# A change to a kernel

A Trainium2 kernel in Tile. Each change is traced through the code before it is run; then its result is given, and at the end why.

## The inputs

From the reference program:

~~~python
D_MODEL = 1024
BATCH = 1
SEQ = 256
DEPTH = 4
N_MIXERS = 3
HEAD_DIM = 64
PLE_DIM = 256
D_FF = 4 * D_MODEL
NORM_EPS = 1e-6
NEG_INF = -1e30
Q_BLOCK = 128
REL_BUCKETS = 32
REL_MAX_DIST = 128
REL_HEADS = D_MODEL // HEAD_DIM
DA_HEADS = D_MODEL // (2 * HEAD_DIM)
DA_IN = 3 * D_MODEL
NSA_HEADS = D_MODEL // HEAD_DIM
NSA_KV_GROUPS = 4
NSA_GROUP_SIZE = NSA_HEADS // NSA_KV_GROUPS
NSA_CMP_LEN = 32
NSA_CMP_STRIDE = 16
NSA_CMP_HIDDEN = 256
NSA_SEL_LEN = 64
NSA_TOP_N = 16
NSA_WINDOW = 512
NSA_Q_CHUNK = 64
NSA_FORCE_SCORE = 1e4
NSA_KV_DIM = NSA_KV_GROUPS * HEAD_DIM
NSA_IN = NSA_HEADS * HEAD_DIM + 6 * NSA_KV_DIM + 3 * NSA_HEADS
FOX_HEADS = D_MODEL // HEAD_DIM
FOX_IN = 3 * D_MODEL + FOX_HEADS
N_DA = (DEPTH + 2) // 3
N_NSA = (DEPTH + 1) // 3
N_FOX = DEPTH // 3
kernel_name = 'hybrid_diff_nsa_fox_trunk'
_drawn_inputs = setup_inputs
def setup_inputs(seed: int = 0) -> dict:
    key = jax.random.key(seed)
    ks = list(jax.random.split(key, 24))
    def nrm(i, shape, scale):
        return jax.random.normal(ks[i], shape, jnp.float32) * scale
    D = D_MODEL
    return {
        'x': nrm(0, (BATCH, SEQ, D), 1.0),
        'p': nrm(1, (DEPTH, BATCH, SEQ, PLE_DIM), 1.0),
        'rel_bias': nrm(2, (REL_BUCKETS, REL_HEADS), 0.5),
        'norm_g': 1.0 + nrm(3, (DEPTH, 4, D), 0.02),
        'mlp_w1': nrm(4, (DEPTH, D, D_FF), D ** -0.5),
        'mlp_w2': nrm(5, (DEPTH, D_FF, D), D_FF ** -0.5),
        'ple_w': nrm(6, (DEPTH, PLE_DIM, D), PLE_DIM ** -0.5),
        'ple_gate_w': nrm(7, (DEPTH, D, D), D ** -0.5),
        'da_w_in': nrm(8, (N_DA, D, DA_IN), D ** -0.5),
        'da_lambda': nrm(9, (N_DA, 4, HEAD_DIM), 0.1),
        'da_subln': 1.0 + nrm(10, (N_DA, 2 * HEAD_DIM), 0.02),
        'da_w_out': nrm(11, (N_DA, D, D), D ** -0.5),
        'nsa_w_in': nrm(12, (N_NSA, D, NSA_IN), D ** -0.5),
        'nsa_cmp_pe': nrm(13, (N_NSA, 2, NSA_CMP_LEN, HEAD_DIM), 0.1),
        'nsa_cmp_w1': nrm(14, (N_NSA, 2, NSA_CMP_LEN * HEAD_DIM, NSA_CMP_HIDDEN), (NSA_CMP_LEN * HEAD_DIM) ** -0.5),
        'nsa_cmp_w2': nrm(15, (N_NSA, 2, NSA_CMP_HIDDEN, HEAD_DIM), NSA_CMP_HIDDEN ** -0.5),
        'nsa_w_out': nrm(16, (N_NSA, D, D), D ** -0.5),
        'fox_w_in': nrm(17, (N_FOX, D, FOX_IN), D ** -0.5),
        'fox_b_f': 3.0 + nrm(18, (N_FOX, FOX_HEADS), 1.0),
        'fox_w_out': nrm(19, (N_FOX, D, D), D ** -0.5),
    }
def setup_inputs(seed=0):
    import zlib
    import numpy as np
    out = dict(_drawn_inputs(seed))
    spreads = {}
    factors = {}
    for name, (base, spread) in spreads.items():
        noise = np.random.default_rng([zlib.crc32(name.encode()), seed]).standard_normal(out[name].shape)
        drawn = base * np.exp(spread * noise) if base else spread * noise
        out[name] = __import__('jax').numpy.asarray(drawn.astype(out[name].dtype))
    for name, factor in factors.items():
        out[name] = (out[name] * factor).astype(out[name].dtype)
    return out
~~~

## The kernel

This version passes the check below. Parts that the changes do not touch are left out, as marked.

~~~python
import math
from contextlib import ExitStack
import numpy as np
import concourse.bass as bass
import concourse.tile as tile
from concourse import mybir
from concourse.masks import make_identity
from concourse._compat import with_exitstack
F32 = mybir.dt.float32
F32R = mybir.dt.float32r
BF16 = mybir.dt.bfloat16
AF = mybir.ActivationFunctionType
ALU = mybir.AluOpType
AX = mybir.AxisListType
P = 128
D = 1024
S = 256
DEPTH = 4
KD = D // P
HD = 64
NH = 16
FF = 4096
PLE = 256
EPS = 1e-6
BIG = 1.0e30
NCMP = 15
SKEW = 384
# ... lines 28 to 47 left out
class Trunk:
    def __init__(self, ctx, tc, a):
        self.tc, self.nc, self.a = tc, tc.nc, a
        self.sb = ctx.enter_context(tc.tile_pool(name="sb", bufs=1))
        self.ps = ctx.enter_context(tc.tile_pool(name="ps", bufs=1, space=bass.MemoryType.PSUM))
        self.dr = ctx.enter_context(tc.tile_pool(name="dr", bufs=1, space=bass.MemoryType.DRAM))
        self.n = 0
    def t(self, shape, tag, bufs=1, dt=F32):
        self.n += 1
        return self.sb.tile(shape, dt, tag=tag, bufs=bufs, name=f"{tag}_{self.n}")
    def acc(self):
        self.n += 1
        return self.ps.tile([P, 2, 512], F32, tag="acc", bufs=2, name=f"acc_{self.n}")
    def wk(self):
        self.n += 1
        return self.ps.tile([P, 512], F32, tag="wk", bufs=2, name=f"wk_{self.n}")
    def pj(self):
        self.n += 1
        return self.ps.tile([P, 512], F32, tag="pj", bufs=2, name=f"pj_{self.n}")
    def big(self, dt=F32R):
        return self.t([P, KD, S], "big", 4, dt)
    def s4(self, shape, dt=F32):
        return self.t(shape, "s4", 8, dt)
    def m2(self, shape, dt=F32):
        return self.t(shape, "m2", 5, dt)
    def small(self, shape):
        return self.t(shape, "small", 24)
    def mid(self, shape):
        return self.t(shape, "mid", 7)
    def raw(self, src, shape):
        w = self.t([P] + shape, "raw", 3)
        dst = w if len(shape) == 2 else w.rearrange("p (k g) r d -> p k (g r d)", g=2)
        self.nc.sync.dma_start(dst, src)
        return w
    def split(self, w, shape):
        wh = self.t([P] + shape, "wh", 4, F32R)
        wl = self.t([P] + shape, "wl", 4, F32R)
        self.nc.scalar.activation(wh, w, AF.Copy)
        self.nc.vector.tensor_tensor(wl, w, wh.bitcast(F32), op=ALU.subtract)
        return wh, wl
    def unit(self, src, shape):
        return self.split(self.raw(src, shape), shape)
    def three(self, out, lh, ll, rh, rl, first, last):
        mm = self.nc.tensor.matmul
        mm(out, lh, rh, start=first, stop=False)
        mm(out, lh, rl, start=False, stop=False)
        mm(out, ll, rh, start=False, stop=last)
    def rows(self, src, k0):
        return src[k0 * P : (k0 + 2) * P, :].rearrange("(c p) n -> p c n", p=P)
    def rms(self, src, n_over_cols=1.0 / 32.0):
        nc = self.nc
        junk = self.m2([P, D], BF16)
        ms = self.small([P, 1])
        nc.scalar.activation(junk, src, AF.Square, scale=n_over_cols, accum_out=ms)
        return self.rpow(ms, 1)
# ... lines 103 to 109 left out
    def g_row(self, i, k):
        g = self.t([P, D], "g", 2)
        self.nc.gpsimd.dma_start(g, self.a["norm_g"][i, k : k + 1, :].to_broadcast([P, D]))
        return g
    def transpose_split(self, src, hi, lo, t, scale=None, n=KD, c0=0):
        nc = self.nc
        for b in range(0, n, 4):
            m = min(4, n - b)
            pt = self.wk()
            for c in range(m):
                nc.tensor.transpose(pt[:, c * P : (c + 1) * P], src[:, (b + c) * P : (b + c + 1) * P], self.ident)
            pv = pt[:, : m * P].rearrange("p (c q) -> p c q", q=P)
            oh = hi[:, c0 + b : c0 + b + m, t * P : (t + 1) * P]
            ol = lo[:, c0 + b : c0 + b + m, t * P : (t + 1) * P]
            if scale is None:
                nc.scalar.activation(oh, pv, AF.Copy)
                nc.vector.tensor_tensor(ol, pv, oh.bitcast(F32), op=ALU.subtract)
            else:
                nc.scalar.activation(oh, pv, AF.Copy, scale=scale)
                nc.vector.scalar_tensor_tensor(ol, pv, scale, oh.bitcast(F32), op0=ALU.mult, op1=ALU.subtract)
    def prenorm(self, t, g, hT):
        x = self.x[t]
        r = self.rms(x)
        xn = self.s4([P, D])
        self.nc.vector.scalar_tensor_tensor(xn, x, r, g, op0=ALU.mult, op1=ALU.mult)
        self.transpose_split(xn, hT[0], hT[1], t)
    def postnorm(self, t, y, g):
        nc = self.nc
        x = self.x[t]
        yv = y.rearrange("p a b -> p (a b)")
        r = self.rms(yv)
        d = self.s4([P, D])
        nc.vector.scalar_tensor_tensor(d, yv, r, g, op0=ALU.mult, op1=ALU.mult)
        nc.vector.tensor_tensor(x, x, d, op=ALU.add)
    def lin_a(self, src, aT, done):
        units = [self.unit(self.rows(src, 2 * u), [2, D]) for u in range(4)]
        for t in range(2):
            y = self.acc()
            for u in range(4):
                self.mul_a(y, aT, t, 2 * u, units[u], u == 0, u == 3)
            done(t, y)
    def mul_a(self, y, aT, t, c0, w, first, last):
        ts = slice(t * P, (t + 1) * P)
        for k in range(2):
            for n in range(2):
                ns = slice(n * 512, (n + 1) * 512)
                self.three(
                    y[:, n, :], aT[0][:, c0 + k, ts], aT[1][:, c0 + k, ts],
                    w[0][:, k, ns], w[1][:, k, ns], first and k == 0, last and k == 1,
                )
    def lin_b(self, src, c0, hT):
        w = self.unit(src[:, c0 : c0 + 256].rearrange("(c p) n -> p c n", p=P), [KD, 256])
        o = self.pj()
        for b in range(2):
            for k in range(KD):
                bs = slice(b * P, (b + 1) * P)
                self.three(
                    o[:, b * S : (b + 1) * S], w[0][:, k, bs], w[1][:, k, bs],
                    hT[0][:, k, :], hT[1][:, k, :], k == 0, k == KD - 1,
                )
        return o
    def consts(self, layers):
        nc, a = self.nc, self.a
        self.ident = self.t([P, P], "ident")
        make_identity(nc, self.ident)
        self.nhalf = self.t([P, 16], "nhalf")
        nc.gpsimd.memset(self.nhalf, -0.5)
        cc = self.t([P, 2 * P + 1], "cc")
        nc.gpsimd.dma_start(cc, a["consts"])
        self.triu, self.tri_big, self.cmp_row = cc[:, 0:P], cc[:, P : 2 * P], cc[:, 2 * P : 2 * P + 1]
        self.ones = self.t([P, P], "ones")
        nc.gpsimd.memset(self.ones, 1.0)
        oh = self.t([33, 2, 512], "nb", 2)
        nc.gpsimd.dma_start(oh, a["buckets"])
        tab = self.t([33, NH], "tab")
        nc.gpsimd.memset(tab, BIG)
        nc.gpsimd.dma_start(tab[0:32, :], a["rel_bias"])
        pr = self.wk()
        nc.tensor.matmul(pr[:NH, :], tab, oh[:, 0, :], start=True, stop=True)
        rs = self.m2([NH, 512])
        nc.vector.tensor_copy(rs, pr[:NH, :])
        row = self.dr.tile([NH, 512], F32, tag="row", name="row")
        nc.gpsimd.dma_start(row, rs)
        self.skew = self.dr.tile([NH, P, SKEW], F32, tag="skew", name="skew")
        for h in range(NH):
            src = bass.AP(tensor=row.tensor, offset=row.offset + h * 512, ap=[[0, P], [1, SKEW]])
            nc.gpsimd.dma_start(self.skew[h], src)
        if 1 in layers:
            self.ncb = ncb = self.t([P, 2, NH, NCMP], "ncb")
            for t in range(2):
                pb = self.wk()
                for n in range(NCMP):
                    u0 = P * t - 16 * n - 31 + 256
                    nc.tensor.matmul(pb[:, n * NH : (n + 1) * NH], oh[:, 1, u0 : u0 + P], tab, start=True, stop=True)
                nc.vector.tensor_copy(ncb[:, t, :, :], pb[:, : NCMP * NH].rearrange("p (n h) -> p h n", h=NH))
    def bias_load(self, h0):
        nb = self.t([P, 4, S], "nb", 2)
        k = self.skew
        src = bass.AP(
            tensor=k.tensor, offset=k.offset + h0 * P * SKEW + 127,
            ap=[[SKEW - 1, P], [P * SKEW, 4], [1, S]],
        )
        self.nc.gpsimd.dma_start(nb, src)
        return nb
    def soft(self, e, sc, n, bias):
# ... lines 215 to 223 left out
        return s
    def evac(self, dst, o, scale=1.0):
        self.nc.scalar.activation(dst.rearrange("p a b -> p (a b)"), o, AF.Copy, scale=scale)
    def v_proj(self, src, hT):
        vs = []
        def done(t, y):
            v = self.s4([P, D])
            self.nc.scalar.activation(v, y.rearrange("p a b -> p (a b)"), AF.Copy)
            vs.append(v)
        self.lin_a(src, hT, done)
        return vs
    def diff(self, i, ia, hT):
        nc, a = self.nc, self.a
        w_in = a["da_w_in"][ia]
        lam_init = 0.8 - 0.6 * math.exp(-0.3 * i)
        lf = self.mid([P, 4, HD])
# ... lines 240 to 244 left out
        ll = self.mid([P, HD])
# ... lines 246 to 249 left out
        nc.scalar.activation(le, ld, AF.Exp)
        nlam = self.small([P, 1])
        nc.vector.scalar_tensor_tensor(nlam, le[:, 1:2], -lam_init, le[:, 0:1], op0=ALU.add, op1=ALU.subtract)
        vs = self.v_proj(w_in[:, 2 * D : 3 * D], hT)
        oT = (self.big(), self.big())
        def item(u, t, q, k, shared):
            if t == 0:
                shared["nb"] = self.bias_load(4 * u)
# ... lines 258 to 309 left out
    def pipeline(self, items):
        live = []
        for it in items:
            live.append(it)
            live = [g for g in live if next(g, self) is not self]
        while live:
            live = [g for g in live if next(g, self) is not self]
    def heads(self, w_in, hT, item):
        def items():
            qk = {}
            def project(u):
                qk[u] = self.s4([P, 2, 2, S])
                self.evac(qk[u][:, 0], self.lin_b(w_in, 256 * u, hT), -0.125)
                self.evac(qk[u][:, 1], self.lin_b(w_in, D + 256 * u, hT))
            project(0)
            for u in range(4):
                if u < 3:
                    project(u + 1)
                shared = {}
                for t in range(2):
                    yield item(u, t, qk[u][:, 0], qk[u][:, 1], shared)
        self.pipeline(items())
    def fox(self, i, hT):
        nc, a = self.nc, self.a
        w_in = a["fox_w_in"][0]
        wf = self.m2([P, KD, NH])
        nc.gpsimd.dma_start(wf, w_in[:, 3 * D :].rearrange("(c p) n -> p c n", p=P))
        bf = self.small([P, NH])
        nc.gpsimd.dma_start(bf, a["fox_b_f"][0].unsqueeze(0).to_broadcast([P, NH]))
        vs = self.v_proj(w_in[:, 2 * D : 3 * D], hT)
        pf = self.wk()
        lf = self.small([P, 2, NH])
        for t in range(2):
            ts = slice(t * P, (t + 1) * P)
# ... lines 344 to 354 left out
        nc.scalar.activation(ze, za, AF.Exp, scale=-1.0)
        zl = self.small([P, 2, NH])
        nc.scalar.activation(zl, ze, AF.Ln, bias=1.0)
        nc.vector.scalar_tensor_tensor(lf, z, 0.0, zl, op0=ALU.min, op1=ALU.subtract)
        pc = self.wk()
        nc.tensor.matmul(pc[:NH, 0:P], lf[:, 0, :], self.triu, start=True, stop=True)
        nc.tensor.matmul(pc[:NH, P:S], lf[:, 0, :], self.ones, start=True, stop=False)
        nc.tensor.matmul(pc[:NH, P:S], lf[:, 1, :], self.triu, start=False, stop=True)
        cs = self.mid([NH, S])
        nc.vector.tensor_copy(cs, pc[:NH, :S])
        crow = self.dr.tile([NH, S], F32, tag="crow", name="crow")
        nc.gpsimd.dma_start(crow, cs)
        oT = (self.big(), self.big())
        def item(u, t, q, k, shared):
            if t == 0:
                c1 = shared["c1"] = self.t([P, 4, S], "nb", 2)
                src = bass.AP(tensor=crow.tensor, offset=crow.offset + 4 * u * S, ap=[[0, P], [1, 4 * S]])
                nc.gpsimd.dma_start(c1.rearrange("p a b -> p (a b)"), src)
                tri = self.tri_big.unsqueeze(1).to_broadcast([P, 4, P])
                cb = self.m2([P, 4, P])
                nc.vector.tensor_tensor(cb, c1[:, :, 0:P], tri, op=ALU.add)
                nc.vector.tensor_tensor(c1[:, :, P:S], c1[:, :, P:S], tri, op=ALU.add)
            else:
# ... lines 378 to 406 left out
        return oT
    def split_out(self, o, oT, c0, n, t):
        oh, ol = [z[:, c0 : c0 + n, t * P : (t + 1) * P] for z in oT]
        self.nc.scalar.activation(oh, o, AF.Copy)
        self.nc.vector.tensor_tensor(ol, o, oh.bitcast(F32), op=ALU.subtract)
    def compress(self, kind, kT, kc):
# ... lines 413 to 415 left out
        pp = self.wk()
# ... lines 417 to 423 left out
        blk = self.s4([P, 16, 4, NCMP])
        for g in range(4):
            st = k2[:, g, 0:1]
            src = bass.AP(tensor=st.tensor, offset=st.offset, ap=[st.ap[0], [2, 16], [16, NCMP]])
            nc.vector.tensor_tensor(blk[:, :, g, :], src, peT.unsqueeze(2).to_broadcast([P, 16, NCMP]), op=ALU.add)
        ph = self.wk()
        w1 = a["nsa_cmp_w1"][0, kind].rearrange("(j p) c -> p j c", p=P)
        nb = 4 * NCMP
        ws = [self.raw(w1[:, 8 * u : 8 * u + 8, :], [8, 256]) for u in range(2)]
        for c in range(2):
            for j in range(16):
                nc.tensor.matmul(
                    ph[:, c * nb : (c + 1) * nb], ws[j // 8][:, j % 8, c * P : (c + 1) * P], blk[:, j, :, :].rearrange("p g n -> p (g n)"),
                    start=j == 0, stop=j == 15,
                )
        x = self.mid([P, 2 * nb])
        nc.vector.tensor_copy(x, ph[:, : 2 * nb])
        u = self.mid([P, 2 * nb])
        nc.vector.tensor_tensor(u, x, x, op=ALU.mult)
        nc.vector.tensor_scalar(u, u, 0.044715, 1.0, op0=ALU.mult, op1=ALU.add)
        nc.vector.tensor_tensor(u, u, x, op=ALU.mult)
        nc.scalar.activation(u, u, AF.Exp, scale=-2.0 * math.sqrt(2.0 / math.pi))
# ... lines 446 to 454 left out
        w2 = self.mid([P, 2, 2, HD])
# ... lines 456 to 471 left out
    def nsa(self, i, hT):
        nc, a = self.nc, self.a
        w_in = a["nsa_w_in"][0]
        C0 = NH * HD
        wg = self.m2([P, KD, 48])
        nc.gpsimd.dma_start(wg, w_in[:, C0 + 1536 : C0 + 1584].rearrange("(c p) n -> p c n", p=P))
        ncb = self.ncb
        va = self.s4([P, 2, 2, 256])
        vs = [va[:, 0], va[:, 1]]
        vw = [self.unit(w_in[:, C0 + c : C0 + c + 256].rearrange("(c p) n -> p c n", p=P), [KD, 256]) for c in (768, 1280)]
        pg = self.acc()[:, 0, :]
        for t in range(2):
            ts = slice(t * P, (t + 1) * P)
            pv = self.pj()
            for z in range(2):
                for k in range(KD):
                    self.three(pv[:, z * 256 : (z + 1) * 256], hT[0][:, k, ts], hT[1][:, k, ts], vw[z][0][:, k, :], vw[z][1][:, k, :], k == 0, k == KD - 1)
            nc.scalar.activation(vs[t].rearrange("p a b -> p (a b)"), pv, AF.Copy)
            for k in range(KD):
                for z in range(2):
                    nc.tensor.matmul(
                        pg[:, t * 48 : (t + 1) * 48], hT[z][:, k, ts].bitcast(F32), wg[:, k, :],
                        start=k == 0 and z == 0, stop=k == KD - 1 and z == 1,
                    )
        gate = self.t([P, 2, NH, 3], "gate")
        gv = gate.rearrange("p t h z -> p (t h z)")
        nc.scalar.activation(gv, pg[:, :96], AF.Exp, scale=-1.0)
        nc.vector.tensor_scalar(gv, gv, 1.0, None, op0=ALU.add)
        nc.vector.reciprocal(gv, gv)
        nc.vector.tensor_scalar(gate[:, 0, :, 0], gate[:, 0, :, 0], self.cmp_row, None, op0=ALU.mult)
        kcT = self.mid([P, P])
        vcd = self.mid([P, 4, HD])
        for kind, kc in ((0, kcT), (1, vcd)):
            kT = self.m2([P, 2, S])
            self.evac(kT, self.lin_b(w_in, C0 + 256 * kind, hT))
            self.compress(kind, kT, kc)
        ksw = self.s4([P, 2, 2, S])
        for z, c in ((0, 512), (1, 1024)):
            o = self.lin_b(w_in, C0 + c, hT)
            nc.scalar.activation(ksw[:, :, z, :], o.rearrange("p (a b) -> p a b", a=2), AF.Copy)
        oT = (self.big(), self.big())
        def q_pair(ap):
            src = w_in[:, 512 * ap : 512 * ap + 512].rearrange("(c p) n -> p c n", p=P)
            us = []
            for u in range(2):
                w = self.raw(src[:, 4 * u : 4 * u + 4, :], [8, 4, HD])
                us.append(self.split(w.rearrange("p k r d -> p r k d"), [4, 8, HD]))
            qt = self.s4([P, 4, S])
            for r2 in range(2):
                o = self.pj()
                for rr in range(2):
                    r = 2 * r2 + rr
                    for k in range(KD):
                        w = us[k // 4]
                        st = [z[:, r, 2 * (k % 4) : 2 * (k % 4) + 2, :].rearrange("p g d -> p (g d)") for z in w]
                        self.three(o[:, rr * S : (rr + 1) * S], st[0], st[1], hT[0][:, k, :], hT[1][:, k, :], k == 0, k == KD - 1)
                nc.scalar.activation(qt[:, 2 * r2 : 2 * r2 + 2, :].rearrange("p a b -> p (a b)"), o, AF.Copy, scale=-0.125)
            return qt
        def cmp_soft(ap, t, qt):
            qs = slice(t * P, (t + 1) * P)
            v = self.mid([P, 8, NCMP])
            for g2 in range(2):
                g = 2 * ap + g2
                hs = slice(g2 * HD, (g2 + 1) * HD)
                sc = self.wk()
                for r in range(4):
                    nc.tensor.matmul(sc[:, r * NCMP : (r + 1) * NCMP], qt[hs, r, qs], kcT[hs, 32 * g : 32 * g + NCMP], start=True, stop=True)
                nc.vector.tensor_tensor(
                    v[:, 4 * g2 : 4 * g2 + 4, :], sc[:, : 4 * NCMP].rearrange("p (h n) -> p h n", h=4), ncb[:, t, 4 * g : 4 * g + 4, :], op=ALU.add,
                )
            m = self.small([P, 8])
            nc.vector.tensor_reduce(m, v, axis=AX.X, op=ALU.min)
            nc.vector.tensor_tensor(v, v, m.unsqueeze(2).to_broadcast([P, 8, NCMP]), op=ALU.subtract)
            nc.scalar.activation(v, v, AF.Exp, scale=-1.0)
            s = self.small([P, 8])
            nc.vector.tensor_reduce(s, v, axis=AX.X, op=ALU.add)
            nc.vector.reciprocal(s, s)
            nc.vector.tensor_tensor(s, s, gate[:, t, 8 * ap : 8 * ap + 8, 0], op=ALU.mult)
            pc = self.mid([P, 4, 2, 32])
            nc.gpsimd.memset(pc, 0.0)
            for g2 in range(2):
                nc.vector.tensor_tensor(
                    pc[:, :, g2, 0:NCMP], v[:, 4 * g2 : 4 * g2 + 4, :], s[:, 4 * g2 : 4 * g2 + 4].unsqueeze(2).to_broadcast([P, 4, NCMP]), op=ALU.mult,
                )
            pt = self.wk()
            for r in range(4):
                nc.tensor.transpose(pt[0:HD, r * P : (r + 1) * P], pc[:, r, :, :].rearrange("p g n -> p (g n)"), self.ident)
            pcT = self.m2([P, 4, P])
            g0 = ap * HD
            nc.scalar.activation(pcT[g0 : g0 + HD].rearrange("p a b -> p (a b)"), pt[0:HD, :], AF.Copy)
            return pcT[g0 : g0 + HD]
        def item(ap, t, g2, rp, qt, nb, pcT):
            nk = t + 1
            w = nk * P
# ... lines 566 to 578 left out
            for rr in range(2):
# ... lines 580 to 596 left out
                nc.tensor.matmul(ov, vcd[rows, g, :], pcT[:, r, :], start=False, stop=True)
            self.split_out(po[:, :P].unsqueeze(1), oT, 2 * g + rp, 1, t)
        def items():
            qt = {0: q_pair(0)}
            for ap in range(2):
                if ap == 0:
                    qt[1] = q_pair(1)
                nbs = [self.bias_load(8 * ap + 4 * g2) for g2 in range(2)]
                for t in range(2):
                    pcT = cmp_soft(ap, t, qt[ap])
                    for g2 in range(2):
                        for rp in range(2):
                            yield item(ap, t, g2, rp, qt[ap], nbs[g2], pcT)
        self.pipeline(items())
        return oT
    def mlp(self, i, hT, done):
        nc, a = self.nc, self.a
        w1, w2 = a["mlp_w1"][i], a["mlp_w2"][i]
        NG = FF // 512
        ys = [None, None]
        def up(gi):
            h = (self.s4([P, 4, S], F32R), self.s4([P, 4, S], F32R))
            for b in range(2):
                o = self.lin_b(w1, 512 * gi + 256 * b, hT)
                z = self.m2([P, 512])
                nc.scalar.activation(z, o, AF.Relu)
                q = self.m2([P, 512])
                nc.vector.tensor_tensor(q, z, z, op=ALU.mult)
                hv = [v[:, 2 * b : 2 * b + 2, :].rearrange("p a b -> p (a b)") for v in h]
                nc.scalar.activation(hv[0], q, AF.Copy)
                nc.vector.tensor_tensor(hv[1], q, hv[0].bitcast(F32), op=ALU.subtract)
            return h
        def up_tok(gis):
            h, w = {}, {}
            for gi in gis:
                h[gi] = (self.s4([P, 4, S], F32R), self.s4([P, 4, S], F32R))
                w[gi] = [self.unit(w1[:, 512 * gi + 256 * b : 512 * gi + 256 * b + 256].rearrange("(c p) n -> p c n", p=P), [KD, 256]) for b in range(2)]
            for t in range(2):
                ts = slice(t * P, (t + 1) * P)
                for gi in gis:
                    o = self.pj()
                    for b in range(2):
                        for k in range(KD):
                            self.three(o[:, b * 256 : (b + 1) * 256], hT[0][:, k, ts], hT[1][:, k, ts], w[gi][b][0][:, k, :], w[gi][b][1][:, k, :], k == 0, k == KD - 1)
                    z = self.m2([P, 512])
                    nc.scalar.activation(z, o, AF.Relu)
                    nc.vector.tensor_tensor(z, z, z, op=ALU.mult)
                    self.transpose_split(z, h[gi][0], h[gi][1], t, n=4)
            return h
        def down(gs):
            for gi, h in gs:
                ws[gi] = [self.unit(self.rows(w2, 4 * gi + 2 * u), [2, D]) for u in range(2)]
            for t in range(2):
                if ys[t] is None:
                    ys[t] = self.acc()
                for gi, h in gs:
                    for u in range(2):
                        self.mul_a(ys[t], h, t, 2 * u, ws[gi][u], gi == 0 and u == 0, gi == NG - 1 and u == 1)
                if gs[-1][0] == NG - 1:
                    done(t, ys[t])
        ws = {}
        hs = up_tok((0, 1))
        for gi in range(2, NG):
            down([(gi - 2, hs.pop(gi - 2))])
            hs[gi] = up(gi)
        down([(NG - 2, hs.pop(NG - 2)), (NG - 1, hs.pop(NG - 1))])
    def ple_proj(self, i):
        nc, a = self.nc, self.a
        w = self.unit(self.rows(a["ple_w"][i], 0), [2, D])
        pT = (self.t([P, 2, S], "pT", 2, F32R), self.t([P, 2, S], "pT", 2, F32R))
        pps = []
        pin = self.t([P, 2, PLE], "pin", 1)
        nc.gpsimd.dma_start(pin, a["p"][i, 0].rearrange("(t p) n -> p t n", p=P))
        for t in range(2):
            self.transpose_split(pin[:, t, :], pT[0], pT[1], t, n=2)
        for t in range(2):
            pp = self.s4([P, D])
            for n in range(2):
                y = self.pj()
                ns = slice(n * 512, (n + 1) * 512)
                for k in range(2):
                    ts = slice(t * P, (t + 1) * P)
                    self.three(y, pT[0][:, k, ts], pT[1][:, k, ts], w[0][:, k, ns], w[1][:, k, ns], k == 0, k == 1)
                nc.scalar.activation(pp[:, ns], y, AF.Copy)
            pps.append(pp)
        return pps
    def ple_gate(self, i, xT, pps, done):
        nc = self.nc
        def fin(t, y):
            s = self.s4([P, D])
            nc.scalar.activation(s, y.rearrange("p a b -> p (a b)"), AF.Sigmoid)
            nc.vector.tensor_tensor(s, s, pps[t], op=ALU.mult)
            nc.vector.tensor_tensor(self.x[t], self.x[t], s, op=ALU.add)
            done(t)
        self.lin_a(self.a["ple_gate_w"][i], xT, fin)
    def run(self, layers):
        nc, a = self.nc, self.a
        self.x = []
        for t in range(2):
            x = self.t([P, D], f"x{t}")
            nc.sync.dma_start(x, a["x"][0, t * P : (t + 1) * P, :])
            self.x.append(x)
        self.consts(layers)
        hT = (self.big(), self.big())
# ... lines 701 to 703 left out
        for li, i in enumerate(layers):
            kind = i % 3
            if kind == 0:
                oT = self.diff(i, i // 3, hT)
# ... lines 708 to 715 left out
            hT = (self.big(), self.big())
            def mixed(t, y):
                self.postnorm(t, y, g1)
                self.prenorm(t, g2, hT)
            pps = self.ple_proj(i)
            self.lin_a(w_out, oT, mixed)
            g3 = self.g_row(i, 3)
            xT = (self.big(), self.big())
            def fed(t, y):
                self.postnorm(t, y, g3)
                self.transpose_split(self.x[t], xT[0], xT[1], t)
            self.mlp(i, hT, fed)
            last = li == len(layers) - 1
            if not last:
                hT = (self.big(), self.big())
                g0 = self.g_row(layers[li + 1], 0)
# ... lines 732 to 737 left out
@with_exitstack
def trunk_kernel(ctx: ExitStack, tc: tile.TileContext, a: dict, layers=range(DEPTH)):
    Trunk(ctx, tc, a).run(list(layers))
_INS = [
# ... lines 742 to 746 left out
def kernel(**inputs):
# ... lines 748 to 754 left out
    for name, v in given.items():
        arrays[f"in_{name}_dram"] = v
        a[name] = nc.dram_tensor(f"in_{name}_dram", v.shape, mybir.dt.from_np(v.dtype), kind="ExternalInput").ap()
    a["out"] = nc.dram_tensor("out_0_dram", (1, S, D), F32, kind="ExternalOutput").ap()
# ... lines 759 to 763 left out
~~~

## The check

Each version is built for the chip and then run in the instruction-level simulator with its race detector on. The run must end, and the outputs must be finite and agree with the reference within bounds. A version can fail by a data race, a semaphore race, a deadlock, NaN or inf, wrong values, a read of memory that it has not written, or a refusal by the build. The simulator fills memory that was never written with NaN and refuses most reads of bytes that still belong to an earlier tile. Tile gives a tile its slot at its first write; tiles of one tag take their slots in the order in which the code first writes them, while other ready work may be reordered; a deadlock over slots is found when the kernel is built. The race detector takes semaphore waits and drains, with what follows from them, as order. Queue order serves between TensorE's matmuls and transposes, except in the row-tile case below; on another engine it does not order a compute instruction's write after an earlier compute instruction's read, whatever the distance. It also counts as data races, when nothing orders them, two engines on one PSUM bank and 32-partition quadrant, reads included; two matmuls from different row tiles of one tiling mode into one bank and quadrant; and two Pool instructions in which different Q7 cores both read or both write the same 16 partitions, the cores being counted from each operand's start partition. A wait on an engine's compute instruction covers its earlier compute instructions. Most reads of SBUF or PSUM bytes last written under another tensor's name are refused, padding included.

## Change 1, to the kernel above

~~~diff
--- before.py
+++ after.py
@@ -24,6 +24,9 @@
 EPS = 1e-6
 BIG = 1.0e30
 NCMP = 15
+NRAW = 3
+NSPLIT = 11
+ORDER = [(0, 0), (0, 1), (1, 0), (1, 1), (2, 0), (2, 1), (3, 0), (3, 1)]
 SKEW = 384
 def rel_bucket(dist):
     n = np.maximum(dist, 0)
@@ -73,27 +76,31 @@
     def small(self, shape):
         return self.t(shape, "small", 24)
     def mid(self, shape):
-        return self.t(shape, "mid", 7)
+        return self.t(shape, "mid", 6)
     def raw(self, src, shape):
-        w = self.t([P] + shape, "raw", 3)
+        w = self.t([P] + shape, "raw", NRAW)
         dst = w if len(shape) == 2 else w.rearrange("p (k g) r d -> p k (g r d)", g=2)
         self.nc.sync.dma_start(dst, src)
         return w
     def split(self, w, shape):
-        wh = self.t([P] + shape, "wh", 4, F32R)
-        wl = self.t([P] + shape, "wl", 4, F32R)
+        wh = self.t([P] + shape, "wh", NSPLIT, F32R)
+        wl = self.t([P] + shape, "wl", NSPLIT, F32R)
         self.nc.scalar.activation(wh, w, AF.Copy)
         self.nc.vector.tensor_tensor(wl, w, wh.bitcast(F32), op=ALU.subtract)
         return wh, wl
-    def unit(self, src, shape):
-        return self.split(self.raw(src, shape), shape)
-    def three(self, out, lh, ll, rh, rl, first, last):
+    def unit(self, src, k0, nk, c0, nc):
+        v = src[k0 * P : (k0 + nk) * P, c0 : c0 + nc].rearrange("(c p) n -> p c n", p=P)
+        return self.split(self.raw(v, [nk, nc]), [nk, nc])
+    def panel(self, src, c0, nc, nk):
+        us = [self.unit(src, k, min(nk, KD - k), c0, nc) for k in range(0, KD, nk)]
+        return [tuple(z[:, k % nk, :] for z in us[k // nk]) for k in range(KD)]
+    def three(self, out, l, r, first, last):
         mm = self.nc.tensor.matmul
-        mm(out, lh, rh, start=first, stop=False)
-        mm(out, lh, rl, start=False, stop=False)
-        mm(out, ll, rh, start=False, stop=last)
-    def rows(self, src, k0):
-        return src[k0 * P : (k0 + 2) * P, :].rearrange("(c p) n -> p c n", p=P)
+        mm(out, l[0], r[0], start=first, stop=False)
+        mm(out, l[1], r[0], start=False, stop=False)
+        mm(out, l[0], r[1], start=False, stop=last)
+    def tok(self, aT, k, t):
+        return tuple(z[:, k, t * P : (t + 1) * P] for z in aT)
     def rms(self, src, n_over_cols=1.0 / 32.0):
         nc = self.nc
         junk = self.m2([P, D], BF16)
@@ -141,47 +148,36 @@
         d = self.s4([P, D])
         nc.vector.scalar_tensor_tensor(d, yv, r, g, op0=ALU.mult, op1=ALU.mult)
         nc.vector.tensor_tensor(x, x, d, op=ALU.add)
-    def lin_a(self, src, aT, done):
-        units = [self.unit(self.rows(src, 2 * u), [2, D]) for u in range(4)]
+    def lin_a(self, src, c0, aT, done):
+        w = self.panel(src, c0, D, 1)
         for t in range(2):
             y = self.acc()
-            for u in range(4):
-                self.mul_a(y, aT, t, 2 * u, units[u], u == 0, u == 3)
+            for k in range(KD):
+                self.mul_a(y, self.tok(aT, k, t), w[k], k == 0, k == KD - 1)
             done(t, y)
-    def mul_a(self, y, aT, t, c0, w, first, last):
-        ts = slice(t * P, (t + 1) * P)
-        for k in range(2):
-            for n in range(2):
-                ns = slice(n * 512, (n + 1) * 512)
-                self.three(
-                    y[:, n, :], aT[0][:, c0 + k, ts], aT[1][:, c0 + k, ts],
-                    w[0][:, k, ns], w[1][:, k, ns], first and k == 0, last and k == 1,
-                )
+    def mul_a(self, y, a, w, first, last):
+        for n in range(2):
+            ns = slice(n * 512, (n + 1) * 512)
+            self.three(y[:, n, :], a, (w[0][:, ns], w[1][:, ns]), first, last)
     def lin_b(self, src, c0, hT):
-        w = self.unit(src[:, c0 : c0 + 256].rearrange("(c p) n -> p c n", p=P), [KD, 256])
+        w = self.panel(src, c0, 256, 4)
         o = self.pj()
         for b in range(2):
+            bs = slice(b * P, (b + 1) * P)
             for k in range(KD):
-                bs = slice(b * P, (b + 1) * P)
                 self.three(
-                    o[:, b * S : (b + 1) * S], w[0][:, k, bs], w[1][:, k, bs],
-                    hT[0][:, k, :], hT[1][:, k, :], k == 0, k == KD - 1,
+                    o[:, b * S : (b + 1) * S], (w[k][0][:, bs], w[k][1][:, bs]), (hT[0][:, k, :], hT[1][:, k, :]), k == 0, k == KD - 1,
                 )
         return o
-    def consts(self, layers):
+    def consts(self):
         nc, a = self.nc, self.a
         self.ident = self.t([P, P], "ident")
         make_identity(nc, self.ident)
         self.nhalf = self.t([P, 16], "nhalf")
         nc.gpsimd.memset(self.nhalf, -0.5)
-        cc = self.t([P, 2 * P + 1], "cc")
-        nc.gpsimd.dma_start(cc, a["consts"])
-        self.triu, self.tri_big, self.cmp_row = cc[:, 0:P], cc[:, P : 2 * P], cc[:, 2 * P : 2 * P + 1]
-        self.ones = self.t([P, P], "ones")
-        nc.gpsimd.memset(self.ones, 1.0)
-        oh = self.t([33, 2, 512], "nb", 2)
-        nc.gpsimd.dma_start(oh, a["buckets"])
+        oh = self.onehot()
         tab = self.t([33, NH], "tab")
+        self.tab = tab
         nc.gpsimd.memset(tab, BIG)
         nc.gpsimd.dma_start(tab[0:32, :], a["rel_bias"])
         pr = self.wk()
@@ -194,14 +190,19 @@
         for h in range(NH):
             src = bass.AP(tensor=row.tensor, offset=row.offset + h * 512, ap=[[0, P], [1, SKEW]])
             nc.gpsimd.dma_start(self.skew[h], src)
-        if 1 in layers:
-            self.ncb = ncb = self.t([P, 2, NH, NCMP], "ncb")
-            for t in range(2):
-                pb = self.wk()
-                for n in range(NCMP):
-                    u0 = P * t - 16 * n - 31 + 256
-                    nc.tensor.matmul(pb[:, n * NH : (n + 1) * NH], oh[:, 1, u0 : u0 + P], tab, start=True, stop=True)
-                nc.vector.tensor_copy(ncb[:, t, :, :], pb[:, : NCMP * NH].rearrange("p (n h) -> p h n", h=NH))
+    def onehot(self):
+        oh = self.t([33, 2, 512], "nb", 2)
+        self.nc.gpsimd.dma_start(oh, self.a["buckets"])
+        return oh
+    def cmp_bias(self, ncb):
+        nc = self.nc
+        oh = self.onehot()
+        for t in range(2):
+            pb = self.wk()
+            for n in range(NCMP):
+                u0 = P * t - 16 * n - 31 + 256
+                nc.tensor.matmul(pb[:, n * NH : (n + 1) * NH], oh[:, 1, u0 : u0 + P], self.tab, start=True, stop=True)
+            nc.vector.tensor_copy(ncb[:, t, :, :], pb[:, : NCMP * NH].rearrange("p (n h) -> p h n", h=NH))
     def bias_load(self, h0):
         nb = self.t([P, 4, S], "nb", 2)
         k = self.skew
@@ -224,13 +225,13 @@
         return s
     def evac(self, dst, o, scale=1.0):
         self.nc.scalar.activation(dst.rearrange("p a b -> p (a b)"), o, AF.Copy, scale=scale)
-    def v_proj(self, src, hT):
+    def v_proj(self, src, c0, hT):
         vs = []
         def done(t, y):
             v = self.s4([P, D])
             self.nc.scalar.activation(v, y.rearrange("p a b -> p (a b)"), AF.Copy)
             vs.append(v)
-        self.lin_a(src, hT, done)
+        self.lin_a(src, c0, hT, done)
         return vs
     def diff(self, i, ia, hT):
         nc, a = self.nc, self.a
@@ -250,7 +251,7 @@
         nc.scalar.activation(le, ld, AF.Exp)
         nlam = self.small([P, 1])
         nc.vector.scalar_tensor_tensor(nlam, le[:, 1:2], -lam_init, le[:, 0:1], op0=ALU.add, op1=ALU.subtract)
-        vs = self.v_proj(w_in[:, 2 * D : 3 * D], hT)
+        vs = self.v_proj(w_in, 2 * D, hT)
         oT = (self.big(), self.big())
         def item(u, t, q, k, shared):
             if t == 0:
@@ -322,21 +323,25 @@
                 self.evac(qk[u][:, 0], self.lin_b(w_in, 256 * u, hT), -0.125)
                 self.evac(qk[u][:, 1], self.lin_b(w_in, D + 256 * u, hT))
             project(0)
-            for u in range(4):
-                if u < 3:
-                    project(u + 1)
-                shared = {}
-                for t in range(2):
-                    yield item(u, t, qk[u][:, 0], qk[u][:, 1], shared)
+            shared = {u: {} for u in range(4)}
+            for n, (u, t) in enumerate(ORDER):
+                yield item(u, t, qk[u][:, 0], qk[u][:, 1], shared[u])
+                if n in (0, 2, 4):
+                    project(n // 2 + 1)
         self.pipeline(items())
     def fox(self, i, hT):
         nc, a = self.nc, self.a
         w_in = a["fox_w_in"][0]
         wf = self.m2([P, KD, NH])
         nc.gpsimd.dma_start(wf, w_in[:, 3 * D :].rearrange("(c p) n -> p c n", p=P))
+        tris = self.mid([P, 2, P])
+        nc.gpsimd.dma_start(tris, a["consts"][:, 0 : 2 * P].rearrange("p (a b) -> p a b", a=2))
+        triu, tri_big = tris[:, 0, :], tris[:, 1, :]
+        ones = self.mid([P, P])
+        nc.gpsimd.memset(ones, 1.0)
         bf = self.small([P, NH])
         nc.gpsimd.dma_start(bf, a["fox_b_f"][0].unsqueeze(0).to_broadcast([P, NH]))
-        vs = self.v_proj(w_in[:, 2 * D : 3 * D], hT)
+        vs = self.v_proj(w_in, 2 * D, hT)
         pf = self.wk()
         lf = self.small([P, 2, NH])
         for t in range(2):
@@ -357,9 +362,9 @@
         nc.scalar.activation(zl, ze, AF.Ln, bias=1.0)
         nc.vector.scalar_tensor_tensor(lf, z, 0.0, zl, op0=ALU.min, op1=ALU.subtract)
         pc = self.wk()
-        nc.tensor.matmul(pc[:NH, 0:P], lf[:, 0, :], self.triu, start=True, stop=True)
-        nc.tensor.matmul(pc[:NH, P:S], lf[:, 0, :], self.ones, start=True, stop=False)
-        nc.tensor.matmul(pc[:NH, P:S], lf[:, 1, :], self.triu, start=False, stop=True)
+        nc.tensor.matmul(pc[:NH, 0:P], lf[:, 0, :], triu, start=True, stop=True)
+        nc.tensor.matmul(pc[:NH, P:S], lf[:, 0, :], ones, start=True, stop=False)
+        nc.tensor.matmul(pc[:NH, P:S], lf[:, 1, :], triu, start=False, stop=True)
         cs = self.mid([NH, S])
         nc.vector.tensor_copy(cs, pc[:NH, :S])
         crow = self.dr.tile([NH, S], F32, tag="crow", name="crow")
@@ -370,7 +375,7 @@
                 c1 = shared["c1"] = self.t([P, 4, S], "nb", 2)
                 src = bass.AP(tensor=crow.tensor, offset=crow.offset + 4 * u * S, ap=[[0, P], [1, 4 * S]])
                 nc.gpsimd.dma_start(c1.rearrange("p a b -> p (a b)"), src)
-                tri = self.tri_big.unsqueeze(1).to_broadcast([P, 4, P])
+                tri = tri_big.unsqueeze(1).to_broadcast([P, 4, P])
                 cb = self.m2([P, 4, P])
                 nc.vector.tensor_tensor(cb, c1[:, :, 0:P], tri, op=ALU.add)
                 nc.vector.tensor_tensor(c1[:, :, P:S], c1[:, :, P:S], tri, op=ALU.add)
@@ -426,18 +431,19 @@
             st = k2[:, g, 0:1]
             src = bass.AP(tensor=st.tensor, offset=st.offset, ap=[st.ap[0], [2, 16], [16, NCMP]])
             nc.vector.tensor_tensor(blk[:, :, g, :], src, peT.unsqueeze(2).to_broadcast([P, 16, NCMP]), op=ALU.add)
-        ph = self.wk()
+        ph = [self.wk() for _ in range(2)]
         w1 = a["nsa_cmp_w1"][0, kind].rearrange("(j p) c -> p j c", p=P)
         nb = 4 * NCMP
-        ws = [self.raw(w1[:, 8 * u : 8 * u + 8, :], [8, 256]) for u in range(2)]
-        for c in range(2):
-            for j in range(16):
+        ws = [self.raw(w1[:, 4 * u : 4 * u + 4, :], [4, 256]) for u in range(4)]
+        for j in range(16):
+            for c in range(2):
                 nc.tensor.matmul(
-                    ph[:, c * nb : (c + 1) * nb], ws[j // 8][:, j % 8, c * P : (c + 1) * P], blk[:, j, :, :].rearrange("p g n -> p (g n)"),
+                    ph[c][:, :nb], ws[j // 4][:, j % 4, c * P : (c + 1) * P], blk[:, j, :, :].rearrange("p g n -> p (g n)"),
                     start=j == 0, stop=j == 15,
                 )
         x = self.mid([P, 2 * nb])
-        nc.vector.tensor_copy(x, ph[:, : 2 * nb])
+        for c in range(2):
+            nc.vector.tensor_copy(x[:, c * nb : (c + 1) * nb], ph[c][:, :nb])
         u = self.mid([P, 2 * nb])
         nc.vector.tensor_tensor(u, x, x, op=ALU.mult)
         nc.vector.tensor_scalar(u, u, 0.044715, 1.0, op0=ALU.mult, op1=ALU.add)
@@ -473,38 +479,43 @@
         nc, a = self.nc, self.a
         w_in = a["nsa_w_in"][0]
         C0 = NH * HD
-        wg = self.m2([P, KD, 48])
-        nc.gpsimd.dma_start(wg, w_in[:, C0 + 1536 : C0 + 1584].rearrange("(c p) n -> p c n", p=P))
-        ncb = self.ncb
+        own = self.s4([P, D])
+        ncb = own[:, 0:480].rearrange("p (t h n) -> p t h n", t=2, h=NH)
+        kcT = own[:, 480:608]
+        vcd = own[:, 608:864].rearrange("p (g d) -> p g d", g=4)
+        gate = own[:, 864:960].rearrange("p (t h z) -> p t h z", t=2, h=NH)
+        gv = own[:, 864:960]
+        gp = gv.rearrange("p (t z) -> p t z", t=2)
+        row = self.small([P, 1])
+        nc.gpsimd.dma_start(row, a["consts"][:, 2 * P : 2 * P + 1])
+        self.cmp_bias(ncb)
         va = self.s4([P, 2, 2, 256])
         vs = [va[:, 0], va[:, 1]]
-        vw = [self.unit(w_in[:, C0 + c : C0 + c + 256].rearrange("(c p) n -> p c n", p=P), [KD, 256]) for c in (768, 1280)]
-        pg = self.acc()[:, 0, :]
-        for t in range(2):
-            ts = slice(t * P, (t + 1) * P)
-            pv = self.pj()
-            for z in range(2):
-                for k in range(KD):
-                    self.three(pv[:, z * 256 : (z + 1) * 256], hT[0][:, k, ts], hT[1][:, k, ts], vw[z][0][:, k, :], vw[z][1][:, k, :], k == 0, k == KD - 1)
-            nc.scalar.activation(vs[t].rearrange("p a b -> p (a b)"), pv, AF.Copy)
+        w_vs = self.panel(w_in, C0 + 768, 256, 4)
+        w_vw = self.panel(w_in, C0 + 1280, 304, 3)
+        w_kv = self.panel(w_in, C0, 512, 2)
+        kvT = self.s4([P, 4, S])
+        for t in range(2):
+            y = self.acc()
             for k in range(KD):
-                for z in range(2):
-                    nc.tensor.matmul(
-                        pg[:, t * 48 : (t + 1) * 48], hT[z][:, k, ts].bitcast(F32), wg[:, k, :],
-                        start=k == 0 and z == 0, stop=k == KD - 1 and z == 1,
-                    )
-        gate = self.t([P, 2, NH, 3], "gate")
-        gv = gate.rearrange("p t h z -> p (t h z)")
-        nc.scalar.activation(gv, pg[:, :96], AF.Exp, scale=-1.0)
+                self.three(y[:, 0, :256], self.tok(hT, k, t), w_vs[k], k == 0, k == KD - 1)
+            for k in range(KD):
+                self.three(y[:, 1, :304], self.tok(hT, k, t), w_vw[k], k == 0, k == KD - 1)
+            nc.scalar.activation(vs[t], y[:, :, :256], AF.Copy)
+            nc.vector.tensor_copy(gp[:, t, :], y[:, 1, 256:304])
+            o = self.pj()
+            for k in range(KD):
+                self.three(o, self.tok(hT, k, t), w_kv[k], k == 0, k == KD - 1)
+            kv = self.m2([P, 512])
+            nc.scalar.activation(kv, o, AF.Copy)
+            pt = self.wk()
+            for c in range(4):
+                nc.tensor.transpose(pt[:, c * P : (c + 1) * P], kv[:, c * P : (c + 1) * P], self.ident)
+            nc.scalar.activation(kvT[:, :, t * P : (t + 1) * P], pt.rearrange("p (c q) -> p c q", q=P), AF.Copy)
+        nc.scalar.activation(gv, gv, AF.Exp, scale=-1.0)
         nc.vector.tensor_scalar(gv, gv, 1.0, None, op0=ALU.add)
         nc.vector.reciprocal(gv, gv)
-        nc.vector.tensor_scalar(gate[:, 0, :, 0], gate[:, 0, :, 0], self.cmp_row, None, op0=ALU.mult)
-        kcT = self.mid([P, P])
-        vcd = self.mid([P, 4, HD])
-        for kind, kc in ((0, kcT), (1, vcd)):
-            kT = self.m2([P, 2, S])
-            self.evac(kT, self.lin_b(w_in, C0 + 256 * kind, hT))
-            self.compress(kind, kT, kc)
+        nc.vector.tensor_scalar(gate[:, 0, :, 0], gate[:, 0, :, 0], row, None, op0=ALU.mult)
         ksw = self.s4([P, 2, 2, S])
         for z, c in ((0, 512), (1, 1024)):
             o = self.lin_b(w_in, C0 + c, hT)
@@ -513,20 +524,22 @@
         def q_pair(ap):
             src = w_in[:, 512 * ap : 512 * ap + 512].rearrange("(c p) n -> p c n", p=P)
             us = []
-            for u in range(2):
-                w = self.raw(src[:, 4 * u : 4 * u + 4, :], [8, 4, HD])
-                us.append(self.split(w.rearrange("p k r d -> p r k d"), [4, 8, HD]))
+            for k in range(0, KD, 2):
+                w = self.raw(src[:, k : k + 2, :], [4, 4, HD])
+                us.append(self.split(w.rearrange("p k r d -> p r k d"), [4, 4, HD]))
             qt = self.s4([P, 4, S])
             for r2 in range(2):
                 o = self.pj()
                 for rr in range(2):
                     r = 2 * r2 + rr
                     for k in range(KD):
-                        w = us[k // 4]
-                        st = [z[:, r, 2 * (k % 4) : 2 * (k % 4) + 2, :].rearrange("p g d -> p (g d)") for z in w]
-                        self.three(o[:, rr * S : (rr + 1) * S], st[0], st[1], hT[0][:, k, :], hT[1][:, k, :], k == 0, k == KD - 1)
+                        st = [z[:, r, 2 * (k % 2) : 2 * (k % 2) + 2, :].rearrange("p g d -> p (g d)") for z in us[k // 2]]
+                        self.three(o[:, rr * S : (rr + 1) * S], st, (hT[0][:, k, :], hT[1][:, k, :]), k == 0, k == KD - 1)
                 nc.scalar.activation(qt[:, 2 * r2 : 2 * r2 + 2, :].rearrange("p a b -> p (a b)"), o, AF.Copy, scale=-0.125)
             return qt
+        q0 = q_pair(0)
+        for kind, kc in ((0, kcT), (1, vcd)):
+            self.compress(kind, kvT[:, 2 * kind : 2 * kind + 2, :], kc)
         def cmp_soft(ap, t, qt):
             qs = slice(t * P, (t + 1) * P)
             v = self.mid([P, 8, NCMP])
@@ -597,16 +610,18 @@
                 nc.tensor.matmul(ov, vcd[rows, g, :], pcT[:, r, :], start=False, stop=True)
             self.split_out(po[:, :P].unsqueeze(1), oT, 2 * g + rp, 1, t)
         def items():
-            qt = {0: q_pair(0)}
+            qt = {0: q0}
+            n = 0
             for ap in range(2):
-                if ap == 0:
-                    qt[1] = q_pair(1)
                 nbs = [self.bias_load(8 * ap + 4 * g2) for g2 in range(2)]
                 for t in range(2):
                     pcT = cmp_soft(ap, t, qt[ap])
                     for g2 in range(2):
                         for rp in range(2):
                             yield item(ap, t, g2, rp, qt[ap], nbs[g2], pcT)
+                            n += 1
+                            if n == 1:
+                                qt[1] = q_pair(1)
         self.pipeline(items())
         return oT
     def mlp(self, i, hT, done):
@@ -630,14 +645,13 @@
             h, w = {}, {}
             for gi in gis:
                 h[gi] = (self.s4([P, 4, S], F32R), self.s4([P, 4, S], F32R))
-                w[gi] = [self.unit(w1[:, 512 * gi + 256 * b : 512 * gi + 256 * b + 256].rearrange("(c p) n -> p c n", p=P), [KD, 256]) for b in range(2)]
+                w[gi] = [self.panel(w1, 512 * gi + 256 * b, 256, 4) for b in range(2)]
             for t in range(2):
-                ts = slice(t * P, (t + 1) * P)
                 for gi in gis:
                     o = self.pj()
                     for b in range(2):
                         for k in range(KD):
-                            self.three(o[:, b * 256 : (b + 1) * 256], hT[0][:, k, ts], hT[1][:, k, ts], w[gi][b][0][:, k, :], w[gi][b][1][:, k, :], k == 0, k == KD - 1)
+                            self.three(o[:, b * 256 : (b + 1) * 256], self.tok(hT, k, t), w[gi][b][k], k == 0, k == KD - 1)
                     z = self.m2([P, 512])
                     nc.scalar.activation(z, o, AF.Relu)
                     nc.vector.tensor_tensor(z, z, z, op=ALU.mult)
@@ -645,13 +659,13 @@
             return h
         def down(gs):
             for gi, h in gs:
-                ws[gi] = [self.unit(self.rows(w2, 4 * gi + 2 * u), [2, D]) for u in range(2)]
+                ws[gi] = [self.unit(w2, 4 * gi + k, 1, 0, D) for k in range(4)]
             for t in range(2):
                 if ys[t] is None:
                     ys[t] = self.acc()
                 for gi, h in gs:
-                    for u in range(2):
-                        self.mul_a(ys[t], h, t, 2 * u, ws[gi][u], gi == 0 and u == 0, gi == NG - 1 and u == 1)
+                    for k in range(4):
+                        self.mul_a(ys[t], self.tok(h, k, t), [z[:, 0, :] for z in ws[gi][k]], gi == 0 and k == 0, gi == NG - 1 and k == 3)
                 if gs[-1][0] == NG - 1:
                     done(t, ys[t])
         ws = {}
@@ -662,23 +676,25 @@
         down([(NG - 2, hs.pop(NG - 2)), (NG - 1, hs.pop(NG - 1))])
     def ple_proj(self, i):
         nc, a = self.nc, self.a
-        w = self.unit(self.rows(a["ple_w"][i], 0), [2, D])
-        pT = (self.t([P, 2, S], "pT", 2, F32R), self.t([P, 2, S], "pT", 2, F32R))
-        pps = []
-        pin = self.t([P, 2, PLE], "pin", 1)
+        w = [self.unit(a["ple_w"][i], k, 1, 0, D) for k in range(2)]
+        pT = (self.s4([P, 2, S], F32R), self.s4([P, 2, S], F32R))
+        pin = self.m2([P, 2, PLE])
         nc.gpsimd.dma_start(pin, a["p"][i, 0].rearrange("(t p) n -> p t n", p=P))
+        pd = self.dr.tile([2, P, D], F32, tag=f"pp{i}", name=f"pp{i}")
         for t in range(2):
             self.transpose_split(pin[:, t, :], pT[0], pT[1], t, n=2)
         for t in range(2):
+            y = self.acc()
+            for k in range(2):
+                self.mul_a(y, self.tok(pT, k, t), [z[:, 0, :] for z in w[k]], k == 0, k == 1)
             pp = self.s4([P, D])
-            for n in range(2):
-                y = self.pj()
-                ns = slice(n * 512, (n + 1) * 512)
-                for k in range(2):
-                    ts = slice(t * P, (t + 1) * P)
-                    self.three(y, pT[0][:, k, ts], pT[1][:, k, ts], w[0][:, k, ns], w[1][:, k, ns], k == 0, k == 1)
-                nc.scalar.activation(pp[:, ns], y, AF.Copy)
-            pps.append(pp)
+            nc.scalar.activation(pp, y.rearrange("p a b -> p (a b)"), AF.Copy)
+            nc.gpsimd.dma_start(pd[t], pp)
+        return pd
+    def ple_load(self, pd):
+        pps = [self.s4([P, D]) for _ in range(2)]
+        for t in range(2):
+            self.nc.gpsimd.dma_start(pps[t], pd[t])
         return pps
     def ple_gate(self, i, xT, pps, done):
         nc = self.nc
@@ -688,7 +704,7 @@
             nc.vector.tensor_tensor(s, s, pps[t], op=ALU.mult)
             nc.vector.tensor_tensor(self.x[t], self.x[t], s, op=ALU.add)
             done(t)
-        self.lin_a(self.a["ple_gate_w"][i], xT, fin)
+        self.lin_a(self.a["ple_gate_w"][i], 0, xT, fin)
     def run(self, layers):
         nc, a = self.nc, self.a
         self.x = []
@@ -696,11 +712,12 @@
             x = self.t([P, D], f"x{t}")
             nc.sync.dma_start(x, a["x"][0, t * P : (t + 1) * P, :])
             self.x.append(x)
-        self.consts(layers)
+        self.consts()
         hT = (self.big(), self.big())
         g = self.g_row(layers[0], 0)
         for t in range(2):
             self.prenorm(t, g, hT)
+        pds = {i: self.ple_proj(i) for i in layers}
         for li, i in enumerate(layers):
             kind = i % 3
             if kind == 0:
@@ -717,14 +734,14 @@
             def mixed(t, y):
                 self.postnorm(t, y, g1)
                 self.prenorm(t, g2, hT)
-            pps = self.ple_proj(i)
-            self.lin_a(w_out, oT, mixed)
+            self.lin_a(w_out, 0, oT, mixed)
             g3 = self.g_row(i, 3)
             xT = (self.big(), self.big())
             def fed(t, y):
                 self.postnorm(t, y, g3)
                 self.transpose_split(self.x[t], xT[0], xT[1], t)
             self.mlp(i, hT, fed)
+            pps = self.ple_load(pds[i])
             last = li == len(layers) - 1
             if not last:
                 hT = (self.big(), self.big())
~~~

### Trace

1. Inventory, in diff order.
   - New constants `NRAW = 3`, `NSPLIT = 11`, `ORDER`.
   - Tag `mid` goes from 7 to 6 slots; `wh`/`wl` from 4 to 11, with smaller tiles.
   - `unit`, `three`, `lin_a`, `mul_a` get new signatures, `panel` and `tok` are new, `lin_b` uses `panel`, and units have fewer rows.
   - `consts` drops `cc`, `ones` and `ncb`; `onehot` and `cmp_bias` use tag `nb` and the kept `tab`.
   - `heads` projects after items 0, 2, 4.
   - `fox` puts the triangles and ones in `mid`.
   - `compress` uses two `wk` banks and four `raw` tiles.
   - `nsa` packs `ncb`, `kcT`, `vcd`, `gate` into one `s4` tile, projects token-major, and moves `q_pair`.
   - `up_tok` uses panels and `down` four units a group. `ple_proj` runs early and parks results in DRAM; `ple_load` fetches them.

2. Does SBUF still fit? Largest unit tile: `[1,1024]`, `[4,256]`, `[2,512]`, `[4,4,64]` are 4096 bytes; `[3,304]` is 3648. So raw 3×4096 = 12288, `wh` and `wl` 45056 each. Visible others: `big` 32768, `s4` 32768, `m2` 10240, `small` 24×128 = 3072, `mid` 6144, `g` 8192, `nb` 8192, `x0`/`x1` 8192, ident 512, nhalf 64, tab 64. Sum: 65536+10240+3072+6144+12288+90112+8192+8192+8192+640 = 212608. The Trainium skill gives about 208 KiB usable. The margin is about 200 bytes. The old total by the same count is 211360, so growth is 1248. Unseen lines could hold another tag; on the printed lines it fits, narrowly.

3. Do panels index correctly? `panel(..., 304, 3)` makes units of 3, 3, 2 rows of chunks; k=0 maps to unit 0 row 0, k=4 to unit 1 row 1, k=7 to unit 2 row 1. With nk=1 every k has its own unit. Column end for `w_vw` is 1024+1280+304 = 2608, equal to NSA_IN. `three` computes hi·hi, lo·hi, hi·lo, the same three products; start and stop sit on the first and last. Closed.

4. Can `wh` or `raw` slots deadlock? `lin_a` holds 8 of 11, `up_tok` 2×2×2 = 8, `nsa` 2+3+4 = 9, the last `down` 8, `q_pair` 4. Each group fits, and a following group waits only on matmuls that precede it. `raw` is freed by the two split operations.

5. `compress` asks for four `raw` tiles with three slots: can the fourth never arrive? The loop is now `for j in range(16): for c in range(2)`. Trips j=0..3 use only `ws[0]`; after j=3, c=1 that tile is free, without `ws[3]` having been needed. `ws[3]` is first read at j=12. With the old c-outer order this would have cycled; the inversion closes it.

6. Do the interleaved groups disturb each other's written-bits? `ph = [self.wk() for _ in range(2)]` are separate one-bank tiles, so the `first_mm` clear described on the Trainium skill's PSUM page stays in each group's bank. `wk` has two slots; `pp` must be freed first. Its reading lies partly in unseen lines, but `peT` feeds `blk` before `ph` is written, so no wait in the reverse direction shows.

7. `nsa` views: 0..480 is 2×16×15, 480..608 is 128, 608..864 is 4×64, 864..960 is 2×48. No overlap inside 1024. `cmp_bias(ncb)` writes ncb; both trips copy logits into `gp`; `gv` is read after both. `compress` writes `kcT` and `vcd`, in unseen lines, as before but through slices. `row` is loaded before the gate multiply.

8. Token projection: bank 0 of `y` takes 256 columns, bank 1 takes 304, the last 48 being gates. `vs[t]` and `y[:, :, :256]` are both `[P,2,256]`. ScalarE and VectorE both read bank 1, and Tile serializes two engines on a bank of one tensor. `kv` columns c·128 transpose to `kvT[:, c, t*P:...]`; chunks 0,1 are keys, 2,3 values, matching the former `lin_b` layout.

9. `s4` pressure in `nsa`: own, va, kvT, ksw, q0, then `blk`: 6 of 8, plus anything unseen in `compress`. In the items kvT is gone: own, va, ksw, q0, q1 hold 5, so 3 remain for items against 4 before. Item allocations are left out, so three sufficing is not shown. Their count per stage is not guessed at.

10. `q_pair` layout: raw `[4,4,64]` is (k g), r, d with 2 k's; `us[k // 2]`, rows `2 * (k % 2)`. k=7 gives unit 3, rows 2 and 3. Correct. q1 is made after the first item's first step, with at most one live item; it is needed only at ap=1, after eight items.

11. `heads`: `project(0)` precedes item (0,0); after n=0, 2, 4 come projects 1, 2, 3; first uses are at n=2, 4, 6. `shared[u]` keeps t=0's load for t=1. The old order also had two live `qk` tiles.

12. `fox`: `tris` holds one `mid` slot through the items, `ones` only until `pc`; with `cs` that is 3 of 6. Item and z lines are partly unseen. In `nsa` `mid` gains: 7 minus 2 held gave 5, now 6. `nb` serves `oh` briefly, then bias loads.

13. DRAM: `pd[t]` is written by DMA from `pp` under tags `pp0`..`pp3`, one slot each, and read in `ple_load`. Tile tracks DRAM pool tiles and sets the semaphore waits, so the read waits for the full completion. `pin`, `pT` and `pp` are ordinary `m2` and `s4` tiles. `ple_proj` uses `acc` before any MLP holds both slots; `ys` in `mlp` now sees no other `acc` user.

14. MLP: `down` rows `4 * gi + k`, `tok(h, k, t)` with k=0..3; start only at gi=0, k=0, stop at gi=7, k=3. For gi=3 both flags are false. `s4` peaks at 6 for h, with pps now absent. Closed.

15. Weighing: no certain fault on the printed lines. The riskiest new access is the fourth `raw` tile in `compress`, closed by the j-outer loop. Residual doubts are the margin of about 200 bytes and the three item slots of `s4` in `nsa`. The forecast is a pass; a build-time slot deadlock or space refusal is the likeliest alternative.

Verdict before the run: it passes the check (chance of passing: 75 in 100).

### Result

The version passed the check.

## Why change 1 passed

A near version deadlocked:

~~~text
DeadlockException: Deadlock detected!
Tile g_1132_5585 (needed by I-5586, InstDMACopy from kernel.py::119) is waiting for a slot of tag 'g' of pool 'sb' (bufs=2); all of that tag's slots are held by g_1078_5367, g_1079_5369.
Tile nb_949_4870 (needed by I-4871, InstDMACopy from kernel.py::213) is waiting for a slot of tag 'nb' of pool 'sb' (bufs=2); all of that tag's slots are held by nb_819_4322, nb_820_4324.
Tile raw_798_4188 (needed by I-4189, InstDMACopy from kernel.py::83) is waiting for a slot of tag 'raw' of pool 'sb' (bufs=3); all of that tag's slots are held by raw_795_4182, raw_796_4184, raw_797_4186.
[cut]
~~~

From that version to this one:

~~~diff
--- before.py
+++ after.py
@@ -432,16 +432,17 @@
             src = bass.AP(tensor=st.tensor, offset=st.offset, ap=[st.ap[0], [2, 16], [16, NCMP]])
             nc.vector.tensor_tensor(blk[:, :, g, :], src, peT.unsqueeze(2).to_broadcast([P, 16, NCMP]), op=ALU.add)
-        ph = self.wk()
+        ph = [self.wk() for _ in range(2)]
         w1 = a["nsa_cmp_w1"][0, kind].rearrange("(j p) c -> p j c", p=P)
         nb = 4 * NCMP
         ws = [self.raw(w1[:, 4 * u : 4 * u + 4, :], [4, 256]) for u in range(4)]
-        for c in range(2):
-            for j in range(16):
+        for j in range(16):
+            for c in range(2):
                 nc.tensor.matmul(
-                    ph[:, c * nb : (c + 1) * nb], ws[j // 4][:, j % 4, c * P : (c + 1) * P], blk[:, j, :, :].rearrange("p g n -> p (g n)"),
+                    ph[c][:, :nb], ws[j // 4][:, j % 4, c * P : (c + 1) * P], blk[:, j, :, :].rearrange("p g n -> p (g n)"),
                     start=j == 0, stop=j == 15,
                 )
         x = self.mid([P, 2 * nb])
-        nc.vector.tensor_copy(x, ph[:, : 2 * nb])
+        for c in range(2):
+            nc.vector.tensor_copy(x[:, c * nb : (c + 1) * nb], ph[c][:, :nb])
         u = self.mid([P, 2 * nb])
         nc.vector.tensor_tensor(u, x, x, op=ALU.mult)
~~~

The tightest place is `compress`: `ws` asks for four `raw` tiles from `NRAW = 3` slots. The loop `for j in range(16): for c in range(2)` keeps it alive. Both `c` halves of `ws[0]` finish at j=3, so its slot passes to the fourth tile, which is first read at j=12.

The near version ran `c` outside. Its c=0 pass needed `ws[3]` at j=12, while `ws[0]`, `ws[1]` and `ws[2]` were still owed their c=1 reads, which keep queue order behind the c=0 matmuls in the one bank of `ph`, so no slot could be freed. The message agrees: `raw_798_4188` waits while `raw_795_4182`, `raw_796_4184` and `raw_797_4186` hold all three. The waiting `g` and `nb` tiles are likely downstream. The build found the cycle, so there was no program. The kernel before the change also ran `c` outside, but had only two `raw` tiles of `[8, 256]`.

The rule comes from the message and the code: a slot returns only after a tile's last access, read or write, and that access must not depend on a tile waiting for the slot.

With `start=j == 0` for each `c`, the inversion needs the separate banks of `ph = [self.wk() for _ in range(2)]`. In one bank, the c=1 `start` at j=0 would clear the written-bits of c=0's columns, by the Trainium skill's PSUM page, and c=0 at j=1 would overwrite its first product. That mixture was not run.

On a chip. No chip run of this version is shown, and a pass in the simulator leaves that open.

The trace in hindsight. The forecast was right. Step 5 decided it and named the cycle that the near version hit; step 6 closed the partner risk, the shared bank.

Step 14 is false in "peaks at 6 for h": `up_tok` makes two groups of two tiles, and each `down` precedes the next `up`, so the code needs four; early allocation ahead of a release could take up to the eight slots of the tag.

Step 2's 212608 and 211360 recount correctly. The pass settles step 2's margin, and step 9's doubt whether three `s4` slots suffice for items. Steps 6, 9, 10 and 12 leaned partly on left-out lines of `compress`, `item` and `fox`.

To carry over. When a change splits a weight into more tiles than its tag has slots, and the matmuls that read them must keep their order (as in one PSUM bank of one tile), check that the loop order finishes every read of the first tile before it needs the tile that must take its slot. If that order interleaves accumulation groups that each have their own `start`, check that they lie in separate PSUM banks or in different quadrants.
